# Reordering the three-way token split around the routing step, and a first gather that begins before the sample block's split is complete

A Trainium2 kernel in raw Bass, reviewed for correctness before it was run.

## The reference

~~~python
import jax, jax.numpy as jnp
from jax import lax
import numpy as np
D_MODEL = 1024
BATCH = 1
SEQ = 256
DEPTH = 1
DEC_BATCH = 1
DEC_SEQ = 32
PAST_LEN = 128
CHUNK = 64
D_MIX = D_MODEL
HGRN_WIDTH = D_MIX // 2
HGRN_KDIM = 128
HGRN_HEADS = HGRN_WIDTH // HGRN_KDIM
HGRN_VDIM = HGRN_WIDTH // HGRN_HEADS
CONV_CH = D_MIX - HGRN_WIDTH
CONV_WIDTH = 31
IN_COLS = 4 * HGRN_WIDTH + 2 * CONV_CH
N_EXPERTS = 32
TOP_K = 4
D_FF = D_MODEL
SWIGLU_LIMIT = 7.0
SWIGLU_ALPHA = 1.702
PLE_DIM = 256
MOE_BLOCK = 128
EPS = 1e-6
kernel_name = 'hybrid_hgrn2_conformer_moe_stream_step'
def _rmsnorm(x, g):
    x32 = x.astype(jnp.float32)
    y = x32 * lax.rsqrt(jnp.mean(x32 * x32, axis=-1, keepdims=True) + EPS)
    return y.astype(x.dtype) * g
def _layernorm(x, g, b):
    x32 = x.astype(jnp.float32)
    mu = jnp.mean(x32, axis=-1, keepdims=True)
    var = jnp.mean(jnp.square(x32 - mu), axis=-1, keepdims=True)
    return ((x32 - mu) * lax.rsqrt(var + EPS)).astype(x.dtype) * g + b
def _hgrn2_scan(q, logf, k, v, s0, chunk):
    bsz, t, h, _ = q.shape
    dv = v.shape[-1]
    n = t // chunk
    def to_chunks(a):
        return a.reshape(bsz, n, chunk, h, a.shape[-1]).transpose(1, 0, 3, 2, 4)
    causal = jnp.tril(jnp.ones((chunk, chunk), dtype=bool))[:, :, None]
    def step(s, xs):
        qc, gc, kc, vc = xs
        b = jnp.cumsum(gc, axis=2)
        decay = jnp.exp(jnp.where(causal, b[:, :, :, None, :] - b[:, :, None, :, :], -jnp.inf))
        scores = jnp.einsum('bhtk,bhsk,bhtsk->bhts', qc, kc, decay)
        o = jnp.einsum('bhts,bhsv->bhtv', scores, vc) + jnp.einsum('bhtk,bhkv->bhtv', qc * jnp.exp(b), s)
        b_last = b[:, :, -1:, :]
        s_new = jnp.exp(b_last[:, :, 0, :])[..., None] * s + jnp.einsum('bhsk,bhsv->bhkv', kc * jnp.exp(b_last - b), vc)
        return s_new, o
    s_fin, o = lax.scan(step, s0, (to_chunks(q), to_chunks(logf), to_chunks(k), to_chunks(v)))
    return o.transpose(1, 0, 3, 2, 4).reshape(bsz, t, h, dv), s_fin
def _moe(x2d, w_router, b_router, w_gate_up, b_gate_up, w_down, b_down):
    n_tok, d = x2d.shape
    logits = (x2d @ w_router + b_router).astype(jnp.float32)
    top_val, top_idx = lax.top_k(logits, TOP_K)
    gates = jax.nn.softmax(top_val, axis=-1).astype(x2d.dtype)
    n_assign = n_tok * TOP_K
    flat_e = top_idx.reshape(n_assign)
    order = jnp.argsort(flat_e)
    sorted_e = flat_e[order]
    tok = order // TOP_K
    counts = jnp.bincount(flat_e, length=N_EXPERTS)
    padded = ((counts + MOE_BLOCK - 1) // MOE_BLOCK) * MOE_BLOCK
    pad_end = jnp.cumsum(padded)
    pad_start = pad_end - padded
    grp_start = jnp.cumsum(counts) - counts
    dest = pad_start[sorted_e] + (jnp.arange(n_assign) - grp_start[sorted_e])
    n_blocks = -(-n_assign // MOE_BLOCK) + N_EXPERTS
    rows = n_blocks * MOE_BLOCK
    xs = jnp.zeros((rows, d), x2d.dtype).at[dest].set(x2d[tok])
    block_e = jnp.minimum(jnp.searchsorted(pad_end, jnp.arange(n_blocks) * MOE_BLOCK, side='right'), N_EXPERTS - 1)
    def expert_block(args):
        xb, e = args
        gu = xb @ w_gate_up[e] + b_gate_up[e]
        gate = jnp.minimum(gu[:, :D_FF], SWIGLU_LIMIT)
        up = jnp.clip(gu[:, D_FF:], -SWIGLU_LIMIT, SWIGLU_LIMIT)
        hid = (up + 1.0) * (gate * jax.nn.sigmoid(SWIGLU_ALPHA * gate))
        return hid @ w_down[e] + b_down[e]
    ys = lax.map(expert_block, (xs.reshape(n_blocks, MOE_BLOCK, d), block_e)).reshape(rows, d)
    w_sorted = gates.reshape(n_assign)[order]
    return jnp.zeros_like(x2d).at[tok].add(w_sorted[:, None] * ys[dest])
def _layer(x, pe, s0, conv_buf, chunk, lb, norm_mix, w_in, hgrn_norm, conv_w, conv_b, conv_ln_g, conv_ln_b,
           w_out, norm_ffn, w_router, b_router, w_gate_up, b_gate_up, w_down, b_down, w_ple, norm_ple, w_ple_gate):
    bsz, t, _ = x.shape
    h = _rmsnorm(x, norm_mix)
    proj = h @ w_in
    q, fz, inp, g, u_a, u_b = jnp.split(
        proj, [HGRN_WIDTH, 2 * HGRN_WIDTH, 3 * HGRN_WIDTH, 4 * HGRN_WIDTH, 4 * HGRN_WIDTH + CONV_CH], axis=-1)
    def heads(a):
        return a.astype(jnp.float32).reshape(bsz, t, HGRN_HEADS, -1)
    lb_h = lb.reshape(HGRN_HEADS, HGRN_KDIM)
    f = lb_h + (1.0 - lb_h) * jax.nn.sigmoid(heads(fz))
    o, s_new = _hgrn2_scan(heads(q), jnp.log(f), 1.0 - f, heads(inp), s0.astype(jnp.float32), chunk)
    o = _rmsnorm(o, hgrn_norm.reshape(HGRN_HEADS, HGRN_VDIM).astype(jnp.float32))
    o = o.reshape(bsz, t, HGRN_WIDTH).astype(x.dtype) * jax.nn.silu(g)
    u = u_a * jax.nn.sigmoid(u_b)
    upad = jnp.concatenate([conv_buf.astype(u.dtype), u], axis=1)
    c = lax.conv_general_dilated(upad, conv_w[:, None, :], window_strides=(1,), padding='VALID',
                                 dimension_numbers=('NWC', 'WIO', 'NWC'), feature_group_count=CONV_CH) + conv_b
    new_buf = upad[:, -(CONV_WIDTH - 1):]
    c = jax.nn.silu(_layernorm(c, conv_ln_g, conv_ln_b))
    x = x + jnp.concatenate([o, c], axis=-1) @ w_out
    x = x + _moe(_rmsnorm(x, norm_ffn).reshape(bsz * t, D_MODEL), w_router, b_router,
                 w_gate_up, b_gate_up, w_down, b_down).reshape(bsz, t, D_MODEL)
    x = x + jax.nn.sigmoid(_rmsnorm(x, norm_ple) @ w_ple_gate) * (pe @ w_ple)
    return x, s_new.astype(x.dtype), new_buf
def setup_inputs(seed: int = 0) -> dict:
    key = jax.random.key(seed)
    ks = jax.random.split(key, 32)
    f32 = jnp.float32
    def nrm(k, shape, scale):
        return jax.random.normal(k, shape, f32) * scale
    def gain(k, shape):
        return 1.0 + nrm(k, shape, 0.05)
    return {
        'x_prompt': nrm(ks[0], (BATCH, SEQ, D_MODEL), 1.0),
        'x_sample': nrm(ks[1], (DEC_BATCH, DEC_SEQ, D_MODEL), 1.0),
        'state_hgrn': nrm(ks[2], (DEPTH, DEC_BATCH, HGRN_HEADS, HGRN_KDIM, HGRN_VDIM), 0.5),
        'cache_conv': nrm(ks[3], (DEPTH, DEC_BATCH, CONV_WIDTH - 1, CONV_CH), 0.5),
        'p_prompt': nrm(ks[4], (DEPTH, BATCH, SEQ, PLE_DIM), 1.0),
        'p_sample': nrm(ks[5], (DEPTH, DEC_BATCH, DEC_SEQ, PLE_DIM), 1.0),
        'norm_mix': gain(ks[6], (DEPTH, D_MODEL)),
        'w_in': nrm(ks[7], (DEPTH, D_MODEL, IN_COLS), D_MODEL ** -0.5),
        'hgrn_lb_logits': nrm(ks[8], (DEPTH + 1, HGRN_WIDTH), 0.5),
        'hgrn_norm': gain(ks[9], (DEPTH, HGRN_WIDTH)),
        'conv_w': nrm(ks[10], (DEPTH, CONV_WIDTH, CONV_CH), CONV_WIDTH ** -0.5),
        'conv_b': nrm(ks[11], (DEPTH, CONV_CH), 0.01),
        'conv_ln_g': gain(ks[12], (DEPTH, CONV_CH)),
        'conv_ln_b': nrm(ks[13], (DEPTH, CONV_CH), 0.01),
        'w_out': nrm(ks[14], (DEPTH, D_MIX, D_MODEL), D_MIX ** -0.5),
        'norm_ffn': gain(ks[15], (DEPTH, D_MODEL)),
        'w_router': nrm(ks[16], (DEPTH, D_MODEL, N_EXPERTS), D_MODEL ** -0.5),
        'b_router': nrm(ks[17], (DEPTH, N_EXPERTS), 0.01),
        'w_gate_up': nrm(ks[18], (DEPTH, N_EXPERTS, D_MODEL, 2 * D_FF), D_MODEL ** -0.5),
        'b_gate_up': nrm(ks[19], (DEPTH, N_EXPERTS, 2 * D_FF), 0.01),
        'w_down': nrm(ks[20], (DEPTH, N_EXPERTS, D_FF, D_MODEL), D_FF ** -0.5),
        'b_down': nrm(ks[21], (DEPTH, N_EXPERTS, D_MODEL), 0.01),
        'w_ple': nrm(ks[22], (DEPTH, PLE_DIM, D_MODEL), PLE_DIM ** -0.5),
        'norm_ple': gain(ks[23], (DEPTH, D_MODEL)),
        'w_ple_gate': nrm(ks[24], (DEPTH, D_MODEL, D_MODEL), D_MODEL ** -0.5),
        'norm_final': gain(ks[25], (D_MODEL,)),
    }
def reference(x_prompt, x_sample, state_hgrn, cache_conv, p_prompt, p_sample, norm_mix, w_in, hgrn_lb_logits,
              hgrn_norm, conv_w, conv_b, conv_ln_g, conv_ln_b, w_out, norm_ffn, w_router, b_router, w_gate_up,
              b_gate_up, w_down, b_down, w_ple, norm_ple, w_ple_gate, norm_final):
    lb_all = jnp.cumsum(jax.nn.softmax(hgrn_lb_logits.astype(jnp.float32), axis=0), axis=0)
    bp = x_prompt.shape[0]
    s0_prompt = jnp.zeros((bp, HGRN_HEADS, HGRN_KDIM, HGRN_VDIM), jnp.float32)
    buf0_prompt = jnp.zeros((bp, CONV_WIDTH - 1, CONV_CH), x_prompt.dtype)
    sample_len = x_sample.shape[1]
    yp, ys = x_prompt, x_sample
    sp_list, cp_list, ss_list, cs_list = [], [], [], []
    for l in range(DEPTH):
        params = (norm_mix[l], w_in[l], hgrn_norm[l], conv_w[l], conv_b[l], conv_ln_g[l], conv_ln_b[l], w_out[l],
                  norm_ffn[l], w_router[l], b_router[l], w_gate_up[l], b_gate_up[l], w_down[l], b_down[l],
                  w_ple[l], norm_ple[l], w_ple_gate[l])
        yp, sp, cp = _layer(yp, p_prompt[l], s0_prompt, buf0_prompt, CHUNK, lb_all[l], *params)
        ys, ss, cs = _layer(ys, p_sample[l], state_hgrn[l], cache_conv[l], sample_len, lb_all[l], *params)
        sp_list.append(sp)
        cp_list.append(cp)
        ss_list.append(ss)
        cs_list.append(cs)
    y_prompt = _rmsnorm(yp, norm_final)
    y_sample = _rmsnorm(ys, norm_final)
    return (y_prompt, y_sample, jnp.stack(sp_list), jnp.stack(cp_list), jnp.stack(ss_list), jnp.stack(cs_list))
_drawn_inputs = setup_inputs
def setup_inputs(seed=0):
    import zlib
    import numpy as np
    out = dict(_drawn_inputs(seed))
    spreads = {}
    factors = {'b_gate_up': 8.0, 'b_down': 8.0, 'norm_ple': 7.537}
    for name, (base, spread) in spreads.items():
        noise = np.random.default_rng([zlib.crc32(name.encode()), seed]).standard_normal(out[name].shape)
        drawn = base * np.exp(spread * noise) if base else spread * noise
        out[name] = __import__('jax').numpy.asarray(drawn.astype(out[name].dtype))
    for name, factor in factors.items():
        out[name] = (out[name] * factor).astype(out[name].dtype)
    return out
~~~

## The kernel before

This version passed the check below.

Parts that the change does not touch are left out, as marked.

~~~python
from contextlib import ExitStack
import numpy as np
import concourse.bass as bass
from concourse import mybir
ALU = mybir.AluOpType
ACT = mybir.ActivationFunctionType
F32 = mybir.dt.float32
BF16 = mybir.dt.bfloat16
I32 = mybir.dt.int32
U32 = mybir.dt.uint32
AX = mybir.AxisListType.X
P = 128
D = 1024
DC = D // P
NB = 3
SEQ, DEC = 256, 32
T = SEQ + DEC
ROWS = [P, P, DEC]
H, KD = 4, 128
W = H * KD
CW = 31
PAD = CW - 1
UP = PAD + SEQ + PAD + DEC
CV = UP - PAD
CH = 32
NCH = T // CH
HALVES = [16, 8, 4, 2, 1]
NLEV = len(HALVES) + 1
E = 32
TOPK = 4
SLOTS = 64
PAIRS = E // 2
OVER = 4
LIST = 24
MORE = SEQ * TOPK // SLOTS + DEC * TOPK // SLOTS
RING = 6
UNIT = 4096
SLOTS_E = 9
PER = 12
BODY = 36
SMALL = 1080
EPS = 1e-6
LIMIT, ALPHA = 7.0, 1.702
TINY = 2.0 ** -64
C_ID, C_TRI, C_ONE, C_IOTA, C_MASK, C_EYE, C_OVER = 0, 128, 256, 384, 448, 640, 674
C_END = C_OVER + OVER * PAIRS
R_MIX, R_FFN, R_PLE, R_LB, R_CB, R_LG, R_LBI, R_HN, R_END = 0, 8, 16, 24, 32, 36, 40, 44, 48
R_XG = R_END + CW * H
# ... lines 49 to 91 left out
def program(nc, a, o):
    with ExitStack() as ctx:
        def sb(name, cols, dt=F32):
            return ctx.enter_context(nc.sbuf_tensor(name, [P, cols], dt))
        def sem(name):
            return ctx.enter_context(nc.semaphore(name))
        ps = ctx.enter_context(nc.psum_tensor("ps", [P, 8, 512], F32))
# ... lines 99 to 133 left out
        ARENA = 19088
# ... lines 135 to 144 left out
        U = blocks(U_flat, H)
# ... lines 146 to 157 left out
        A_Q = DC * T
        A_CONV = A_Q + 3 * H * T + H * UP
        A_QD = A_CONV + H * CV
        A_ST = A_QD + 2 * H * T + NB * W
# ... lines 162 to 198 left out
        ex(ARENA - UNIT - at2[0])
        selb = blocks(arena[:, 2 * D:2 * D + NB * P // 2].bitcast(BF16))
        oneh = arena[:, 2 * D + NB * P // 2:A_Q].bitcast(BF16)
        eye = cst[:, C_EYE:C_EYE + E + 2]
# ... lines 203 to 206 left out
        junk3, nfin = xs[:, 0:D], xs[:, D:2 * D]
        xsb = xs[:, :].bitcast(BF16).rearrange("p (b k n) -> p b k n", b=2, k=3)
        xssb = xs_s[:, :].bitcast(BF16)
        biasb = bias[:, :].bitcast(BF16)
        def pcol(at, n):
# ... lines 212 to 214 left out
        S = {n: sem(n) for n in (
# ... lines 216 to 226 left out
            "wexp", "msk_ready", "gat_ready", "pos_mm", "table_ready", "xs_h", "xs_rh", "xs_rh_s", "xs_m",
            "xs_rm", "xs_rm_s", "xs_l", "gT_mm", "wr_ready", "x2_lo", "x2_hi", "bias_ready", "zero_ready",
            "gw_zero",
            "unit_done", "oneh_ready", "sel_cur", "sel_ready", "selg_cur", "selg_ready",
            "gath_mm", "gath_ev",
            "xt3_mm", "xt_ev", "gate_ready", "sig_ready", "up_ready", "gs_ready", "hid_ready", "hidt_mm",
            "hidt_ev", "y_ev", "gw_mm", "gw_ev", "comb_mm", "comb_add",
# ... lines 234 to 245 left out
        GROUPS = [1, 0, 5, 4, 2, 3]
        PROJ_DONE = [4, 8, 15, 16, 19, 22]
        O_BANK = (0, 6, 7)
        UP_BANK = (1, 2, 6, 7)
        LAST_BANK = (0, 1, 2, 3, 6, 7)
        T3_BANK = (4, 5, 0, 1, 2, 3)
        PG_BANK = (4, 5, 6, 7, 0, 1)
        GATE_ORDER = (0, 2, 1)
        PL_BANK = (4, 4, 4, 3, 2, 7)
        PL_ORDER = (0, 2, 1, 3, 4, 5)
        X_BANK = ((1, 2), (5, 6), 7)
        ROW_OF = [(a["x_prompt"], 0), (a["x_prompt"], P), (a["x_sample"], 0)]
        @block.sync
        def _(sp):
# ... lines 260 to 329 left out
            for n in range(2):
                sp.wait_ge(S["unit_done"], steps * PER + (n + 1 - SLOTS_E))
                sp.dma_start((gate0, gate1)[n], a["w_ple_gate"][0, :, n * W:(n + 1) * W].rearrange(
                    "(c p) n -> p c n", p=P)).then_inc(S[f"gate_in{n}"], 16)
            sp.wait_ge(S["gath_mm"], steps * 2 + 2)
            sp.dma_start(nfin, a["norm_final"].rearrange("(o n) -> o n", o=1).broadcast_to([P, D])
                         ).then_inc(S["nfin_in"], 16)
# ... lines 337 to 342 left out
        def _(pe):
            mm, tr = nc.tensor.matmul, nc.tensor.transpose
            pe.wait_ge(S["id_in"], 16)
            pe.wait_ge(S["mix_in"], 16)
# ... lines 347 to 376 left out
            ROUND = (0, 3, 4, 5, 6, 7)
# ... lines 378 to 383 left out
            def columns(u, part=range(4)):
                w = slot(u).rearrange("p (c n) -> p c n", c=DC)
                for cc in part:
                    if u == 0 and cc == 0:
                        pe.wait_ge(S["w_in_head"], 16)
                    elif cc == (2 if u == 0 else 0):
                        pe.wait_ge(full[u], 16)
                    bank = free_bank(4 * u + cc if u < 2 else 8 + 2 * cc + (u - 2))
                    for k in range(DC):
                        t = mm(ps[:, bank, 0:T], w[:, k, cc * P:(cc + 1) * P], hT[:, k, :],
                               start=(k == 0), stop=(k == DC - 1))
                    t.then_inc(S["proj_mm"], 1)
            def row_block(src, w, b, bank, ks, last, w_from=0):
                for k in ks:
                    if b < 2:
                        t = mm(ps[:, bank, :], src[:, k, b * P:(b + 1) * P], w[:, k - w_from, :],
                               start=(k == 0), stop=(k == last), skip_group_check=True)
                    else:
                        for q in range(4):
                            t = mm(ps[q * DEC:(q + 1) * DEC, bank, 0:P], src[:, k, SEQ:T],
                                   w[:, k - w_from, q * P:(q + 1) * P], start=(k == 0), stop=(k == last),
                                   tile_position=(0, q * DEC), skip_group_check=True)
                return t
            def level(l):
# ... lines 408 to 417 left out
                for i in range(NCH):
                    b, j = divmod(i, 4)
                    for h in range(H):
                        t = mm(out[j * CH:(j + 1) * CH, b, h, :], h4(lks)[:, h, i * CH:(i + 1) * CH],
                               h4(lqs)[:, h, i * CH:(i + 1) * CH], start=True, stop=True,
                               tile_position=(0, j * CH))
                t.then_inc(S["lev_mm"], 1)
# ... lines 425 to 468 left out
            def updates(b):
                for h in range(H):
                    for i in chunks_of[b]:
                        j = i % 4
                        t = mm(ps[:, UP_BANK[j], h * KD:(h + 1) * KD],
                               KdT[j * CH:(j + 1) * CH, b, h * KD:(h + 1) * KD],
                               v[j * CH:(j + 1) * CH, b, h * KD:(h + 1) * KD], start=True, stop=True,
                               tile_position=(j * CH, 0), skip_group_check=True)
                t.then_inc(S["um_mm"], 1)
            def outputs(b):
                oo = ps[:, O_BANK[b], :]
                for h in range(H):
                    for i in chunks_of[b]:
                        j = i % 4
                        if i > 0:
                            state = ahead[i] if i < NCH - 1 else Ss
                            mm(oo[j * CH:(j + 1) * CH, h * KD:(h + 1) * KD], h4(Qd)[:, h, i * CH:(i + 1) * CH],
                               state[:, h * KD:(h + 1) * KD], start=(h == 0), stop=False,
                               tile_position=(0, j * CH), skip_group_check=True)
                for h in range(H):
                    for i in chunks_of[b]:
                        j = i % 4
                        pm = score[j * CH:(j + 1) * CH, b, h, :]
                        t = mm(oo[j * CH:(j + 1) * CH, h * KD:(h + 1) * KD], pm,
                               v[j * CH:(j + 1) * CH, b, h * KD:(h + 1) * KD],
                               start=(i == 0 and h == 0), stop=True,
                               tile_position=(j * CH, j * CH), skip_group_check=True)
                t.then_inc(S["o_mm"], 1)
            updates(0)
# ... lines 498 to 526 left out
            def sample_rows(ks):
                for k in ks:
                    for q in range(4):
                        lo = q % 2 * 2 * P
                        t = mm(ps[q * DEC:(q + 1) * DEC, X_BANK[2], 0:2 * P], mixT[:, k, SEQ:T],
                               wout[q // 2][:, k, lo:lo + 2 * P], start=(k == 0), stop=(k == DC - 1),
                               tile_position=(0, q * DEC), skip_group_check=True)
                return t
            def out_first(b, halves=range(2)):
# ... lines 536 to 554 left out
            for cc in range(H):
                pe.wait_ge(S["conv_ready"], cc + 1)
                t = mm(ps[:, 3, 0:T], ones, cacc[:, cc, 0:T], start=(cc == 0), stop=(cc == H - 1))
                if cc == 1:
                    per_layer(0)
# ... lines 560 to 563 left out
            for cc in range(H):
                pe.wait_ge(S["csq_ready"], cc + 1)
                t = mm(ps[:, 3, 0:T], ones, csq[:, cc, :], start=(cc == 0), stop=(cc == H - 1))
            t.then_inc(S["var_mm"], 1)
            pe.wait_ge(S["pl_ready"], 2)
# ... lines 569 to 571 left out
            TB = ((3, 4), (1, 2), (5, 6))
            def turn_rows(b):
                n = ROWS[b]
                pe.wait_ge(S["x2_ready"], (2, 4, 5)[b])
                if b == 0:
                    pe.wait_ge(S["pl_ready"], 4)
                for c in range(DC):
                    t = tr(ps[:, TB[b][c // 4], (c % 4) * n:(c % 4 + 1) * n],
                           X2[0:n, b, c * P:(c + 1) * P], cs(C_ID, n, n))
                    if c % 4 == 3:
                        t.then_inc(S["xt2_mm"], 1)
            def router(b):
                n = ROWS[b]
                pe.wait_ge(S["x2_lo"], b + 1)
                pe.wait_ge(S["x2_hi"], b + 1)
                for k in range(DC):
                    t = mm(ps[0:n, 3, b * E:(b + 1) * E], hT[:, k, b * P:b * P + n], wr[:, k * E:(k + 1) * E],
                           start=(k == 0), stop=(k == DC - 1))
                t.then_inc(S["lg_mm"], 1)
            for b in range(2):
                pe.wait_ge(S["mixc_ready"], b + 1)
                for n in range(2):
                    row_block(mixT, wout[n], b, X_BANK[b][n], range(4, DC), DC - 1).then_inc(S["out_mm"], 1)
            turn_rows(0)
            pe.wait_ge(S["mixc_ready"], 3)
            sample_rows(range(4, DC)).then_inc(S["out_mm"], 1)
            turn_rows(1)
            pe.wait_ge(S["wr_ready"], 1)
            router(0)
            turn_rows(2)
            router(1)
            router(2)
            per_layer(4)
            pe.wait_ge(S["msk_ready"], 1)
            mm(ps[:, 0, 0:4 * E], tri, msk4, start=True, stop=False, skip_group_check=True)
            for b2 in range(NB):
                t = mm(ps[:, 0, (b2 + 1) * E:4 * E].rearrange("p (b e) -> p b e", e=E), ones,
                       msk[:, b2, :].unsqueeze(1).broadcast_to([P, NB - b2, E]),
                       start=False, stop=(b2 == NB - 1), skip_group_check=True)
            t.then_inc(S["pos_mm"], 1)
            per_layer(5)
            G, PP, QQ = 0, 4, 6
            def gather(j):
                pe.wait_ge(S["sel_ready"], j + 1)
                for n in range(2):
                    cols = slice(n * 512, (n + 1) * 512)
                    for b in range(2):
                        for k in range(3):
                            mm(ps[:, PP + n, :], selb[:, b, :], xsb[:, b, k, cols],
                               start=(b == 0 and k == 0), stop=False)
                    mm(ps[:, PP + n, :], selb[0:96, 2, :], xssb[0:96, cols],
                       start=False, stop=True).then_inc(S["gath_mm"], 1)
            def turn_tokens(j):
                for n in range(2):
                    pe.wait_ge(S["gath_ev"], j * 2 + (n + 1))
                    for c in range(4 * n, 4 * n + 4):
                        lo = 256 * (c // 2) + c % 2
                        t = tr(ps[:, PP + n, (c % 4) * P:(c % 4 + 1) * P], gath[:, lo:lo + 255:2], ident)
                    t.then_inc(S["xt3_mm"], 1)
            pe.wait_ge(S["xs_l"], NB)
            gather(0)
            turn_tokens(0)
            pe.wait_ge(S["gat_ready"], 1)
            for b in range(NB):
                t = tr(ps[0:E, 6, b * P:b * P + ROWS[b]], gat[0:ROWS[b], b, :], cs(C_ID, ROWS[b], ROWS[b]))
            t.then_inc(S["gT_mm"], 1)
            pe.wait_ge(S["bd_in"], 16)
            pe.wait_ge(S["bias_ready"], 1)
            def combine(j, b):
                if b == 0:
                    pe.wait_ge(S["gw_ev"], j + 1)
                    pe.wait_ge(S["y_ev"], j * 2 + 2)
                for n in range(2):
                    if b:
                        pe.wait_ge(S["comb_add"], j * 5 + (n + 1))
                    mm(ps[:, QQ + n, :], gw[:, b * P:(b + 1) * P],
                       ybuf[:, n * 512:(n + 1) * 512], start=True, stop=True).then_inc(S["comb_mm"], 1)
            def combine_sample(j):
                pe.wait_ge(S["comb_add"], j * 5 + 4)
                for n in range(2):
                    for q in range(4):
                        t = mm(ps[q * DEC:(q + 1) * DEC, QQ + 1, n * P:(n + 1) * P], gw[:, SEQ:T],
                               ybuf[:, n * 512 + q * P:n * 512 + (q + 1) * P], start=True, stop=True,
                               tile_position=(0, q * DEC), skip_group_check=True)
                t.then_inc(S["comb_mm"], 1)
            def step(j, body, at):
                pe.wait_ge(S["oneh_ready"], j + 1)
                for e in range(2):
                    for g in range(2):
                        for h in range(2):
                            lo = g * D + h * 512
                            mm(ps[h * 64:h * 64 + 64, G + 2 * e + g, :], oneh[0:96, e * 64:e * 64 + 64],
                               biasb[0:96, lo:lo + 512], start=True, stop=False,
                               tile_position=(0, h * 64), skip_group_check=True)
                def landed(k):
                    u = at + k
                    pe.wait_ge(landed_in[u % SLOTS_E], body(u % SLOTS_E) + 16 * (u // SLOTS_E + 1))
                def gate_up(k):
                    landed(k)
                    e, kk = divmod(k, 4)
                    w = place_of(at + k).rearrange("p (c n) -> p c n", c=2)
                    for c in range(2):
                        for g in range(2):
                            for h in range(2):
                                lo = g * D + h * 512
                                t = mm(ps[h * 64:h * 64 + 64, G + 2 * e + g, :],
                                       xT[:, 2 * kk + c, e * 64:e * 64 + 64], w[:, c, lo:lo + 512],
                                       start=False, stop=(kk == 3 and c == 1),
                                       tile_position=(0, h * 64), skip_group_check=True)
                    t.then_inc(S["unit_done"], 1)
                def turn_hidden(e):
# ... lines 683 to 687 left out
                def down(k):
# ... lines 689 to 691 left out
                    for c in range(4):
                        for n in range(2):
                            t = mm(ps[n * 64:n * 64 + 64, PP + e, :],
                                   hidT[:, c, half * 64:half * 64 + 64], w[:, c, n * 512:(n + 1) * 512],
                                   start=(half == 0 and c == 0), stop=(half == 1 and c == 3),
                                   tile_position=(0, n * 64), skip_group_check=True)
                    t.then_inc(S["unit_done"], 1)
                pe.wait_ge(S["xt_ev"], j * 2 + 2)
                gate_up(0)
                gate_up(1)
                pe.wait_ge(S["y_ev"], j * 2 + 2)
                gather(j + 1)
                gate_up(2)
                combine(j, 0)
# ... lines 706 to 737 left out
            def ending(steps):
                pe.wait_ge(S["gw_ev"], steps + 1)
                pe.wait_ge(S["y_ev"], steps * 2 + 2)
                def last_combine(b):
                    for n in range(2):
                        bank = LAST_BANK[2 * b + n]
                        if b < 2:
                            t = mm(ps[:, bank, :], gw[:, b * P:(b + 1) * P], ybuf[:, n * W:(n + 1) * W],
                                   start=True, stop=True)
                        else:
                            for q in range(4):
                                t = mm(ps[q * DEC:(q + 1) * DEC, bank, 0:P], gw[:, SEQ:T],
                                       ybuf[:, n * W + q * P:n * W + (q + 1) * P], start=True, stop=True,
                                       tile_position=(0, q * DEC))
                        t.then_inc(S["comb_mm"], 1)
# ... lines 753 to 785 left out
        def _(act):
# ... lines 787 to 813 left out
            ROUND = (0, 3, 4, 5, 6, 7)
# ... lines 815 to 925 left out
            act.wait_ge(S["out_done"], 64)
            act.dma_start(ybuf[0:E, :], a["b_down"][0]).then_inc(S["bd_in"], 16)
            def high(b):
                act.wait_ge(S["xn2_ready"], b + 1)
                n = ROWS[b]
                out = xsb[:, b, 0, :] if b < 2 else xssb[0:DEC, :]
                fn(out, X2[0:n, b, :], ACT.Copy, scale=rstd[0:n, b:b + 1]).then_inc(S["xs_h"], 1)
            def middle(b):
                act.wait_ge(*((S["xs_rh"], b + 1) if b < 2 else (S["xs_rh_s"], 1)))
                if b < 2:
                    copy(xsb[:, b, 1, :], xn2[:, b, :]).then_inc(S["xs_m"], 1)
                else:
                    copy(xssb[DEC:2 * DEC, :], xn2[DEC:2 * DEC, b, :]).then_inc(S["xs_m"], 1)
            def low(b):
                act.wait_ge(*((S["xs_rm"], b + 1) if b < 2 else (S["xs_rm_s"], 1)))
                if b < 2:
                    copy(xsb[:, b, 2, :], xn2[:, b, :]).then_inc(S["xs_l"], 1)
                else:
                    copy(xssb[2 * DEC:3 * DEC, :], xn2[2 * DEC:3 * DEC, b, :]).then_inc(S["xs_l"], 1)
            def tokens_hi(b):
                n = ROWS[b]
                act.wait_ge(S["xt2_mm"], 2 * b + 2)
                copy(hT[:, 4:8, b * P:b * P + n], ps[:, ((3, 4), (1, 2), (5, 6))[b][1], 0:4 * n].rearrange(
                    "p (c t) -> p c t", c=4)).then_inc(S["x2_hi"], 1)
            def square_of(b):
                act.wait_ge(S["x2_ready"], (2, 4, 5)[b])
                square(1, b, junk2)
            square_of(0)
            root(1, 0)
            high(0)
            middle(0)
            square_of(1)
            low(0)
            root(1, 1)
            tokens_hi(0)
            tokens_hi(1)
            square_of(2)
            root(1, 2)
            tokens_hi(2)
            high(1)
            high(2)
            middle(1)
            middle(2)
            low(1)
            act.wait_ge(S["top_ready"], 1)
            for b in range(NB):
                fn(wts[:, b, :], top[:, b, 0:TOPK], ACT.Exp, bias=ntop[:, b:b + 1],
                   accum_out=wsum[:, b:b + 1]).then_inc(S["wexp"], 1)
            per_layer(4)
            low(2)
            def copy_gathered(j):
                for n in range(2):
                    act.wait_ge(S["gath_mm"], j * 2 + (n + 1))
                    copy(gath[:, n * 512:(n + 1) * 512], ps[:, 4 + n, :]).then_inc(S["gath_ev"], 1)
            per_layer(5)
            copy_gathered(0)
            act.wait_ge(S["gT_mm"], 1)
            act.wait_ge(S["gw_zero"], 1)
            copy(gw[0:E, :], ps[0:E, 6, 0:T]).then_inc(S["gw_ev"], 1)
            def step(j):
                copy_gathered(j + 1)
                for n in range(2):
                    act.wait_ge(S["gate_ready"], j * 2 + (n + 1))
                    fn(sgm, gbuf, ACT.Sigmoid, scale=ALPHA).then_inc(S["sig_ready"], 1)
                    act.wait_ge(S["hidt_mm"], j * 2 + (n + 1))
                    copy(hidT,
                         ps[:, 6 + n, :].rearrange("p (c s) -> p c s", c=4)).then_inc(S["hidt_ev"], 1)
                for e in range(2):
                    act.wait_ge(S["unit_done"], j * PER + 10 + 2 * e)
                    rows = slice(e * 64, e * 64 + 64)
                    copy(ybuf[rows, 0:512], ps[0:64, 4 + e, :])
                    copy(ybuf[rows, 512:D], ps[64:P, 4 + e, :]).then_inc(S["y_ev"], 1)
            with act.Fori(0, PAIRS) as j:
                step(j)
            act.wait_ge(S["table_ready"], 1)
            n_more = act.value_load(tbl[0:1, 0:1], min_val=0, max_val=MORE)
            with act.If(n_more > 0):
                with act.Fori(0, n_more) as i:
                    step(i + PAIRS)
            steps = n_more + PAIRS
            for b in range(NB):
                act.wait_ge(S["comb_add"], steps * 5 + (2 * b + 2))
                square(2, b, junk3)
            for b in range(NB):
                root(2, b)
            def gate_rows(b, n):
                act.wait_ge(S["pg_mm"], 2 * GATE_ORDER.index(b) + n + 1)
                bank = PG_BANK[2 * b + n]
                if b < 2:
                    ins = fn(sg[:, b, n * W:(n + 1) * W], ps[:, bank, :], ACT.Sigmoid, scale=rstd[:, b:b + 1])
                else:
# ... lines 1017 to 1069 left out
        def _(dve):
            V = nc.vector
# ... lines 1072 to 1135 left out
            def exponents(l):
# ... lines 1137 to 1142 left out
                c, e = (x.rearrange("p (i t) -> p i t", t=2 * m) for x in (cf, lev))
                middle = c[:, :, m - 1:m].broadcast_to([P, H * T // (2 * m), m])
                V.tensor_tensor(e[:, :, 0:m], middle, c[:, :, 0:m], ALU.subtract)
                V.tensor_tensor(e[:, :, m:2 * m], c[:, :, m:2 * m], middle, ALU.subtract
                                ).then_inc(S["lev_neg"], 1)
            def level_q(l):
# ... lines 1149 to 1343 left out
            def tokens_lo(b):
                n = ROWS[b]
                dve.wait_ge(S["xt2_mm"], 2 * b + 1)
                V.tensor_copy(hT[:, 0:4, b * P:b * P + n],
                              ps[:, (3, 1, 5)[b], 0:4 * n].rearrange("p (c t) -> p c t", c=4)
                              ).then_inc(S["x2_lo"], 1)
            def high_off(b):
                n = ROWS[b]
                high = xsb[:, b, 0, :] if b < 2 else xssb[0:DEC, :]
                out, done = (xn2[:, b, :], "xs_rh") if b < 2 else (xn2[DEC:2 * DEC, b, :], "xs_rh_s")
                dve.wait_ge(S["xn2_ready"], b + 1)
                dve.wait_ge(S["xs_h"], b + 1)
                V.scalar_tensor_tensor(out=out, in0=X2[0:n, b, :], scalar=rstd[0:n, b:b + 1], in1=high,
                                       op0=ALU.mult, op1=ALU.subtract).then_inc(S[done], 1)
            def middle_off(b):
                dve.wait_ge(S["xs_m"], b + 1)
                if b < 2:
                    V.tensor_tensor(xn2[:, b, :], xn2[:, b, :], xsb[:, b, 1, :], ALU.subtract
                                    ).then_inc(S["xs_rm"], 1)
                else:
                    rows = slice(DEC, 2 * DEC)
                    V.tensor_tensor(xn2[2 * DEC:3 * DEC, b, :], xn2[rows, b, :], xssb[rows, :], ALU.subtract
                                    ).then_inc(S["xs_rm_s"], 1)
            residual(0, 0)
            residual(0, 1)
            dve.wait_ge(S["out_done"], 64)
            V.memset(gw[E:2 * E, :], 0.0)
            V.memset(gw[2 * E:P, :], 0.0).then_inc(S["gw_zero"], 1)
            mean(1, 0)
            V.memset(ybuf[E:2 * E, :], 0.0).then_inc(S["y_ev"], 1)
            over_mean(0)
            V.memset(ybuf[2 * E:P, :], 0.0).then_inc(S["y_ev"], 1)
            zero_rest(lg[:, 2, :])
            high_off(0)
            residual(1, 0)
            residual(1, 1)
            middle_off(0)
            tokens_lo(0)
            mean(1, 1)
            residual_sample()
            over_mean(1)
            tokens_lo(1)
            mean(1, 2)
            tokens_lo(2)
            over_mean(2)
            high_off(1)
            high_off(2)
            middle_off(1)
            dve.wait_ge(S["lg_mm"], NB)
            for b in range(NB):
                n = ROWS[b]
                ins = V.scalar_tensor_tensor(out=lg[0:n, b, :], in0=ps[0:n, 3, b * E:(b + 1) * E],
                                             scalar=rstd[0:n, b:b + 1], in1=brow[0:n, :],
                                             op0=ALU.mult, op1=ALU.add)
            link(ins)
            for b in range(NB):
                ins = V.max(top[:, b, :], lg[:, b, :])
            link(ins)
            V.tensor_scalar(ntop, top[:, :, 0], -1.0, None, ALU.mult).then_inc(S["top_ready"], 1)
            for b in range(NB):
                ins = V.max_index(topi[:, b, :], top[:, b, :], lg[:, b, :])
            link(ins)
            link(V.tensor_copy(topf, topi))
            chosen = selg.rearrange("p b (k e) -> p b k e", k=TOPK)
            link(V.tensor_tensor(chosen, cs(C_IOTA, E).unsqueeze(1).unsqueeze(1).broadcast_to([P, NB, TOPK, E]),
                                 topf[:, :, 0:TOPK].unsqueeze(3).broadcast_to([P, NB, TOPK, E]), ALU.is_equal))
            link(V.tensor_reduce(msk, chosen.rearrange("p b k e -> p b e k"), AX, ALU.add))
            zero_rest(msk[:, 2, :]).then_inc(S["msk_ready"], 1)
            middle_off(2)
            dve.wait_ge(S["pos_mm"], 1)
            link(V.scalar_tensor_tensor(out=htmp, in0=ps[:, 0, 0:NB * E].rearrange("p (b e) -> p b e", b=NB),
                                        scalar=1.0, in1=msk, op0=ALU.add, op1=ALU.mult))
            link(V.tensor_scalar(posm[:, :, 0:E], htmp, -1.0, None, ALU.add))
            V.tensor_copy(posm[DEC:2 * DEC, 2, 0:E], posm[0:DEC, 2, 0:E])
            link(V.tensor_copy(posm[2 * DEC:3 * DEC, 2, 0:E], posm[0:DEC, 2, 0:E]))
            link(V.tensor_copy(cnt, ps[:, 0, NB * E:NB * E + E]))
            iota_s = cs(C_IOTA, SLOTS).unsqueeze(1).broadcast_to([P, NB * 2, SLOTS])
            def per_slot(x):
                return x.rearrange("p b e -> p (b e)").unsqueeze(2).broadcast_to([P, NB * 2, SLOTS])
            def columns_of(pair2, x):
                return x[:, :, bass.ds(pair2, 2)]
            def place(out, pair2, offset):
                if offset is None:
                    return V.tensor_copy(out, columns_of(pair2, posm))
                return V.tensor_scalar(out, columns_of(pair2, posm), offset, None, ALU.subtract)
            FIRST = 0
            def select(j, pair2, offset):
                if pair2 is not FIRST:
                    dve.wait_ge(S["gath_mm"], j * 2)
                place(cur, pair2, offset).then_inc(S["sel_cur"], 1)
                dve.wait_ge(S["sel_cur"], j + 1)
                V.tensor_tensor(selb.rearrange("p b (e s) -> p (b e) s", e=2), iota_s, per_slot(cur),
                                ALU.is_equal).then_inc(S["sel_ready"], 1)
            def select_bias(j, pair2):
                V.tensor_copy(oneh[0:96, :].rearrange("p (e s) -> p e s", e=2),
                              eye[0:96, bass.ds(pair2, 2)].unsqueeze(2).broadcast_to([96, 2, SLOTS])
                              ).then_inc(S["oneh_ready"], 1)
            def weigh(j, pair2, offset):
                place(curg, pair2, offset)
                V.tensor_copy(curw, columns_of(pair2, gat)).then_inc(S["selg_cur"], 1)
                dve.wait_ge(S["selg_cur"], j * 2 + 1)
                sel = selg.rearrange("p b (e s) -> p (b e) s", e=2)
                V.tensor_tensor(sel, iota_s, per_slot(curg), ALU.is_equal).then_inc(S["selg_cur"], 1)
                dve.wait_ge(S["selg_cur"], j * 2 + 2)
                V.tensor_tensor(sel, sel, per_slot(curw), ALU.mult).then_inc(S["selg_ready"], 1)
            def tokens_out(j, e):
                slots = slice(e * 64, e * 64 + 64)
                for n in range(2):
                    dve.wait_ge(S["xt3_mm"], j * 2 + (n + 1))
                    ins = V.tensor_tensor(xT[:, 4 * n:4 * n + 4, slots],
                                          ps[:, 4 + n, :].rearrange("p (c s) -> p c s", c=4)[:, :, slots],
                                          by_token(R_XG + 4 * n, 4, 64), ALU.mult)
                ins.then_inc(S["xt_ev"], 1)
            select(0, FIRST, None)
            select_bias(0, 0)
            dve.wait_ge(S["wexp"], NB)
            link(V.reciprocal(wsum, wsum))
            link(V.tensor_tensor(wts, wts, wsum.unsqueeze(2).broadcast_to([P, NB, TOPK]), ALU.mult))
            link(V.tensor_tensor(chosen, chosen, wts.unsqueeze(3).broadcast_to([P, NB, TOPK, E]), ALU.mult))
            link(V.tensor_reduce(gat, chosen.rearrange("p b k e -> p b e k"), AX, ALU.add))
            zero_rest(gat[:, 2, :]).then_inc(S["gat_ready"], 1)
            tokens_out(0, 0)
            tokens_out(0, 1)
            link(V.tensor_tensor(pmax, cnt[:, 0:E:2], cnt[:, 1:E:2], ALU.max))
            for b in range(OVER):
                ins = V.tensor_scalar(over[:, b * PAIRS:(b + 1) * PAIRS], pmax, float(SLOTS * (b + 1)), None,
                                      ALU.is_gt)
            link(ins)
            link(V.tensor_reduce(lst[:, 0:1], over, AX, ALU.add))
            V.tensor_copy(tbl[:, 0:1], lst[:, 0:1])
            link(V.tensor_tensor(over, over, cs(C_OVER, OVER * PAIRS), ALU.mult))
            for r in range(LIST // 8):
                link(V.max(lst[:, 8 * r:8 * r + 8], over))
                if r < LIST // 8 - 1:
                    link(V.match_replace(over, lst[:, 8 * r:8 * r + 8], over, 0.0))
            link(V.tensor_scalar(lcode, lst, -1.0, float(OVER * PAIRS), ALU.mult, ALU.add))
            link(V.tensor_scalar(lblk, lcode, float(PAIRS), None, ALU.is_ge))
            for q in range(2, OVER + 1):
                link(V.scalar_tensor_tensor(out=lblk, in0=lcode, scalar=float(PAIRS * q), in1=lblk,
                                            op0=ALU.is_ge, op1=ALU.add))
            link(V.scalar_tensor_tensor(out=lcode, in0=lblk, scalar=-float(PAIRS), in1=lcode,
                                        op0=ALU.mult, op1=ALU.add))
            link(V.tensor_scalar(lblk, lblk, float(SLOTS), float(SLOTS), ALU.mult, ALU.add))
            V.tensor_scalar(tbl[:, 1:1 + LIST], lcode, 2.0, None, ALU.mult).then_inc(S["table_ready"], 1)
            dve.wait_ge(S["pl_mm"], 6)
            link(V.memset(xdec, 0.0))
            dve.wait_ge(S["table_ready"], 1)
            first = dve.value_load(tbl[0:1, 1:2], min_val=0, max_val=E - 2)
            place(posm[:, :, E:E + 2], first, lblk[:, 0:1])
            link(V.tensor_copy(eye[0:96, E:E + 2], eye[0:96, bass.ds(first, 2)]))
            def step(j, this, following):
                select(j + 1, *following)
                dve.wait_ge(S["unit_done"], j * PER + 1)
                select_bias(j + 1, following[0])
                weigh(j, *this)
                add_outputs(j, 0)
                def clamp(e):
# ... lines 1501 to 1612 left out
INS = ["x_prompt", "x_sample", "state_hgrn", "cache_conv", "p_prompt", "p_sample", "norm_mix", "w_in",
# ... lines 1614 to 1616 left out
OUTS = [(1, SEQ, D), (1, DEC, D), (1, 1, H, KD, KD), (1, 1, PAD, W), (1, 1, H, KD, KD), (1, 1, PAD, W)]
def kernel(**inputs):
    import concourse.bacc as bacc
    from concourse.bass_utils import run_bass_kernel_spmd
    nc = bacc.Bacc("TRN2", target_bir_lowering=False, num_devices=1, dynamic_dma_scratch_size=1024)
    arrays, aps, outs = {}, {}, []
    given = {n: np.ascontiguousarray(inputs[n]) for n in INS}
    given["consts"] = constants()
    for name, x in given.items():
        arrays[f"in_{name}"] = x
        aps[name] = nc.dram_tensor(f"in_{name}", x.shape, mybir.dt.from_np(x.dtype), kind="ExternalInput").ap()
    for i, shape in enumerate(OUTS):
        outs.append(nc.dram_tensor(f"out_{i}", shape, F32, kind="ExternalOutput").ap())
# ... lines 1630 to 1633 left out
~~~

## The change

The routing chain (logits, top-k, mask, positions, first selection) is the critical path before the expert loop. The change moves work that routing does not need out of its way: the split of prompt block 1 and of the sample block on the vector engine, and two copies on the scalar engine that ran ahead of the softmax exponentials. The first gather gets its own function. It accumulates the two prompt blocks into both banks once they are split and selected, then waits for the sample block only before the last matmul of each bank.

~~~diff
--- before.py
+++ after.py
@@ -610,8 +610,20 @@
                        start=False, stop=(b2 == NB - 1), skip_group_check=True)
             t.then_inc(S["pos_mm"], 1)
             per_layer(5)
             G, PP, QQ = 0, 4, 6
+            def first_gather():
+                pe.wait_ge(S["xs_l"], 2)
+                pe.wait_ge(S["sel_ready"], 1)
+                for n in range(2):
+                    for b in range(2):
+                        for k in range(3):
+                            mm(ps[:, PP + n, :], selb[:, b, :], xsb[:, b, k, n * W:(n + 1) * W],
+                               start=(b == 0 and k == 0), stop=False)
+                pe.wait_ge(S["xs_l"], NB)
+                for n in range(2):
+                    mm(ps[:, PP + n, :], selb[0:96, 2, :], xssb[0:96, n * W:(n + 1) * W],
+                       start=False, stop=True).then_inc(S["gath_mm"], 1)
             def gather(j):
                 pe.wait_ge(S["sel_ready"], j + 1)
                 for n in range(2):
                     cols = slice(n * 512, (n + 1) * 512)
@@ -627,10 +639,9 @@
                     for c in range(4 * n, 4 * n + 4):
                         lo = 256 * (c // 2) + c % 2
                         t = tr(ps[:, PP + n, (c % 4) * P:(c % 4 + 1) * P], gath[:, lo:lo + 255:2], ident)
                     t.then_inc(S["xt3_mm"], 1)
-            pe.wait_ge(S["xs_l"], NB)
-            gather(0)
+            first_gather()
             turn_tokens(0)
             pe.wait_ge(S["gat_ready"], 1)
             for b in range(NB):
                 t = tr(ps[0:E, 6, b * P:b * P + ROWS[b]], gat[0:ROWS[b], b, :], cs(C_ID, ROWS[b], ROWS[b]))
@@ -964,14 +975,14 @@
             tokens_hi(2)
             high(1)
             high(2)
             middle(1)
-            middle(2)
-            low(1)
             act.wait_ge(S["top_ready"], 1)
             for b in range(NB):
                 fn(wts[:, b, :], top[:, b, 0:TOPK], ACT.Exp, bias=ntop[:, b:b + 1],
                    accum_out=wsum[:, b:b + 1]).then_inc(S["wexp"], 1)
+            middle(2)
+            low(1)
             per_layer(4)
             low(2)
             def copy_gathered(j):
                 for n in range(2):
@@ -1386,10 +1397,8 @@
             mean(1, 2)
             tokens_lo(2)
             over_mean(2)
             high_off(1)
-            high_off(2)
-            middle_off(1)
             dve.wait_ge(S["lg_mm"], NB)
             for b in range(NB):
                 n = ROWS[b]
                 ins = V.scalar_tensor_tensor(out=lg[0:n, b, :], in0=ps[0:n, 3, b * E:(b + 1) * E],
@@ -1408,9 +1417,10 @@
             link(V.tensor_tensor(chosen, cs(C_IOTA, E).unsqueeze(1).unsqueeze(1).broadcast_to([P, NB, TOPK, E]),
                                  topf[:, :, 0:TOPK].unsqueeze(3).broadcast_to([P, NB, TOPK, E]), ALU.is_equal))
             link(V.tensor_reduce(msk, chosen.rearrange("p b k e -> p b e k"), AX, ALU.add))
             zero_rest(msk[:, 2, :]).then_inc(S["msk_ready"], 1)
-            middle_off(2)
+            high_off(2)
+            middle_off(1)
             dve.wait_ge(S["pos_mm"], 1)
             link(V.scalar_tensor_tensor(out=htmp, in0=ps[:, 0, 0:NB * E].rearrange("p (b e) -> p b e", b=NB),
                                         scalar=1.0, in1=msk, op0=ALU.add, op1=ALU.mult))
             link(V.tensor_scalar(posm[:, :, 0:E], htmp, -1.0, None, ALU.add))
@@ -1454,8 +1464,9 @@
                                           ps[:, 4 + n, :].rearrange("p (c s) -> p c s", c=4)[:, :, slots],
                                           by_token(R_XG + 4 * n, 4, 64), ALU.mult)
                 ins.then_inc(S["xt_ev"], 1)
             select(0, FIRST, None)
+            middle_off(2)
             select_bias(0, 0)
             dve.wait_ge(S["wexp"], NB)
             link(V.reciprocal(wsum, wsum))
             link(V.tensor_tensor(wts, wts, wsum.unsqueeze(2).broadcast_to([P, NB, TOPK]), ALU.mult))
~~~

## The check

The check is the build for the chip, then a run in the instruction-level simulator with its race detector on. The run must end, and the outputs must be finite and agree with the reference within bounds. The ways it can end:

A. it passes
B. a data race: two accesses to the same memory (SBUF, PSUM or DRAM) that nothing orders, a PSUM bank conflict among them
C. a semaphore race: a wait that different increments can meet, or an increment or clear that is not ordered with a wait and can change what the wait sees
D. deadlock or hang: instructions wait on each other for ever, whether the build finds the cycle, the simulator stops, or the run times out
E. NaN or inf turns up in an output or on the way
F. wrong values: finite, but they differ from the reference by more than the check allows
G. a read of memory that was never written or still holds another tile's data, or an access out of bounds
H. the build refuses the kernel: no space, an operand or instruction that the hardware rules do not allow, or a check of the builder such as low-precision accumulation
I. the chip stops the program with an error

## The review, before the run

**Deadlock is the first risk, because three in-order queues were reordered against each other.**
- ACT runs `high(1)`, `high(2)`, `middle(1)`, then waits `top_ready`. `middle(1)` needs `xs_rh` 2 from `high_off(1)`, which still precedes DVE's wait on `lg_mm`.
- `top_ready` needs `lg_mm` 3. The routers need `x2_lo`/`x2_hi` 3, and every `tokens_lo`/`tokens_hi` comes earlier in its queue.
- After `msk_ready`, `high_off(2)` needs `xs_h` 3 and `middle_off(1)` needs `xs_m` 2. Both are raised before ACT's wait on `top_ready`.
- ACT then runs `middle(2)` (needs `xs_rh_s` 1) and `low(1)` (needs `xs_rm` 2). DVE supplies both before it waits on `pos_mm`.
- `pos_mm` needs only `msk_ready` and earlier PE work. `select(0, FIRST, None)` skips the `gath_mm` wait.
- `middle_off(2)` needs `xs_m` 3 from `middle(2)`, which needs nothing from PE's gather. ACT's `low(2)` follows, giving `xs_l` 3.
- PE waits `xs_l` 2, `sel_ready` 1, `xs_l` 3. No edge returns from the gather to any of these. No cycle.

**Counts.**
- `xs_h`, `xs_m` and `xs_l` are each raised only by ACT, still in order b = 0, 1, 2. A PE wait for `xs_l` 2 therefore means `low(0)` and `low(1)`.
- `first_gather` raises `gath_mm` twice, bank 4 then bank 5. `copy_gathered(0)` (1, 2), `select(1)` (2) and later `j * 2` waits keep their meaning.
- `xs_rh_s` and `xs_rm_s` are raised once each.

**Reads of `xsb` and `xssb`.**
- At `xs_l` 2, the six slices `xsb[:, b, k]` are complete. `low(1)` follows `middle_off(1)`, which follows `middle(1)`, `high_off(1)` and `high(1)` through semaphores.
- The gather reads `xssb` only after `xs_l` 3. ACT may write it during the prompt matmuls, but it is a view of `xs_s`, not of `xs`.

**`xn2`.**
- The in-place `middle_off(1)` follows `high_off(1)` through `xs_rh` and `xs_m`. `middle_off(2)` follows `high_off(2)` through `xs_rh_s` and `xs_m`. No bare same-engine read-after-write appears.
- `xn2[32:64, 2]` now stays live across `htmp`, `posm`, `cnt`, `cur` and `selb`. If one of these shared its columns, the old `low(2)`, unordered with those DVE writes, would already have raced.
- The same argument covers `lg`, `top`, `selg` and `msk` against `xn2[:, 1]`, which the old `low(1)` read concurrently.

**Lost transitive ordering.**
- DVE used to enter routing having seen `xs_m` 2; now it has seen `xs_h` 2. That still covers ACT's `tokens_hi(2)`, `square_of(2)` and `root(1, 2)`.
- Only `high(2)` and `middle(1)` may now overlap routing. They touch `X2`, `rstd`, `xn2`, `xsb` and `xssb`, none of which the routing code writes.

**PSUM.**
- The gather may now start while ACT evacuates `per_layer(4)`. That is bank 2 by `PL_BANK`, while the gather uses banks 4 and 5.
- Earlier readers of banks 4 and 5 (`tokens_hi(0)`, `tokens_lo(2)`) are closed by the router's waits.
- Bank 2 is reused in `step(0)`. PE still waits `xs_l` 3 first, and `low(2)` is still after `per_layer(4)`. Bank 7 is closed by `gath_ev`.
- Two groups are open at once, but in different banks. The Trainium skill's PSUM page says `first_mm` clears only the output's own 2 KiB bank, so bank 5's start leaves bank 4's partial sum alone.
- Each bank gets one start, one stop and the same matmul order as before, so the numerics are unchanged. The `n * W` columns equal the old `n * 512`.

**Exponentials.** `wts` and `wsum` depend on `top_ready` only. DVE still waits `wexp` 3.

**Least trust:** the SP loads in the omitted lines, which might reuse `xn2` columns on a signal that used to imply `middle_off(2)`. `low(2)` reads the same columns later, so any signal that was safe before must already follow `low(2)`, and hence `middle_off(2)`. The two open groups without `skip_group_check` come second.

A 0.90, B 0.03, C 0.01, D 0.02, E 0.005, F 0.01, G 0.01, H 0.01, I 0.005

Forecast: A.

## The result

The version failed with a data race.

~~~text
RaceCondition: Single-core race (core 0)
READ(small) without proper synchronization with prior op WRITE(small) which is DVE instruction #327, but this READ is only synchronized with DVE instructions through #326.
Prior Instruction I-3919 : DVE Reciprocal wait:S[nsqrt]>=6 out=[dt.float32@small_set+61:[[1080, 128], [1, 1]]] in=[dt.float32@small_set+61:[[1080, 128], [1, 1]]]  update:S[xn2_ready]++1
Current Instruction I-3926 : DVE TensorScalarPtr out=[dt.float32@small_set+183:[[1080, 32], [1, 32]]] in=[dt.float32@ps_set+1600:[[4096, 32], [1, 32]], dt.float32@small_set+61:[[1080, 32], [1, 1]], dt.float32@small_set+63:[[1080, 32], [1, 32]]] op0=AluOpType.mult reverse0=False op1=AluOpType.add reverse1=False apply_transpose=False is_tensor_scalar_addr=False is_scalar_tensor_tensor=True is_tensor_tensor_scan=False negate_second_output=False  update:S[dve]++1
~~~

## The repair

A later version passed the same check. Against the failing version:

~~~diff
--- before.py
+++ after.py
@@ -1392,18 +1392,19 @@
             tokens_lo(0)
             mean(1, 1)
             residual_sample()
             over_mean(1)
             tokens_lo(1)
             mean(1, 2)
             tokens_lo(2)
             over_mean(2)
             high_off(1)
+            dve.wait_ge(S["xn2_ready"], NB)
             dve.wait_ge(S["lg_mm"], NB)
             for b in range(NB):
                 n = ROWS[b]
                 ins = V.scalar_tensor_tensor(out=lg[0:n, b, :], in0=ps[0:n, 3, b * E:(b + 1) * E],
                                              scalar=rstd[0:n, b:b + 1], in1=brow[0:n, :],
                                              op0=ALU.mult, op1=ALU.add)
             link(ins)
             for b in range(NB):
                 ins = V.max(top[:, b, :], lg[:, b, :])
~~~

## Why

**The fault.** Moving `high_off(2)` and `middle_off(1)` below the logits, top-k and mask code took away the only waits that ordered a vector-engine read after an earlier vector-engine write.

The read is in the logits loop: `scalar=rstd[0:n, b:b + 1]`. The tool's current instruction takes PSUM at `ps_set+1600`. That is 3 × 512 + 64, so bank 3 at column 2 × E, and it covers 32 partitions. This is the loop's trip b = 2, and its scalar at `small_set+61` is `rstd[0:32, 2:3]`.

The write is the `DVE Reciprocal` on that same column. It waits on `S[nsqrt]>=6` and raises `xn2_ready`. Its helper's body is left out. The numbers fit the end of `over_mean(2)`: from I-3919, `high_off(1)` gives two waits and one operation, then come the `lg_mm` wait and three logits operations, and the third is I-3926.

**What ordered it before.** Three facts covered the column, all from the two moved calls:
- `high_off(2)` ran `dve.wait_ge(S["xn2_ready"], b + 1)`, a wait for 3.
- It also waited for `xs_h` 3, raised by `high(2)`, which itself waits for `xn2_ready` 3.
- `middle_off(1)` waited for `xs_m` 2, raised by `middle(1)`, which follows `high(2)` in the scalar queue.

**What was left after the change.**
- `high_off(1)` waits for `xn2_ready` 2 and `xs_h` 2. These reach the second reciprocal and `high(1)`, not the third reciprocal.
- `dve.wait_ge(S["lg_mm"], NB)` reaches the routers, and through `x2_lo` 3 it reaches `tokens_lo(2)`. That call stands directly before `over_mean(2)`.

This fits "only synchronized with DVE instructions through #326": #326 would be the copy of `tokens_lo(2)` and #327 the reciprocal. That reading is an inference, since `over_mean` is not printed. Trips b = 0 and b = 1 stay covered by the waits in `high_off(0)` and `high_off(1)`, so b = 2 is the one reported.

**The repair.** It is one line, `dve.wait_ge(S["xn2_ready"], NB)`, before the wait on `lg_mm`. NB is 3, and the third increment belongs to the reciprocal the message names, so the wait means that write is complete. This cures the fault: it is a real wait on the producer's completion, placed ahead of all three logits operations. It cannot block its own producer, because the reciprocal comes earlier in the same queue. The wait for 3 inside `high_off(2)` still stands later and is already met by then.

The repair contains nothing else. It keeps every move, those of `high_off(2)` and `middle_off(1)` among them. The repaired version passed with `first_gather()`, the later `middle(2)` and `low(1)`, and the postponed `middle_off(2)`, so these are not the cause.

**Not settled.** The failing run stopped at its first race, so it gives no values. Whether the simulated logits would have been wrong is not run.

## On a chip

Harm on a chip looks unlikely here but is not shown. The Trainium skill's page "VectorE: DVE Perf Modes" says a per-partition scalar that the preceding `tensor_reduce` wrote, read with no semaphore, came back stale in every trial, and also that one intervening vector operation removed it. Here `high_off(1)` and the first two logits operations stand between the write and the read; if the value were stale after all, the sample block's logits would be scaled wrongly.

## The review in hindsight

The review asked the right question under "Lost transitive ordering" and answered only half of it. It wrote: "Only `high(2)` and `middle(1)` may now overlap routing. They touch `X2`, `rstd`, `xn2`, `xsb` and `xssb`, none of which the routing code writes."

Two things were assumed there. Only scalar-engine work was taken to lose its ordering, so the vector engine's own earlier writes were treated as ordered by the queue. And routing was checked for what it writes, not for what it reads.

The printed code showed both. The logits loop reads `scalar=rstd[0:n, b:b + 1]` for b = 2. The helper `high_off` runs `dve.wait_ge(S["xn2_ready"], b + 1)` before its own read of `rstd`, and the routing code calls `link(ins)`, whose body is left out, between dependent vector operations, which suggests that this kernel does not leave a vector read after a vector write to queue order. Listing the waits inside the moved `high_off(2)` and asking which later line needed `xn2_ready` 3 would have found the fault.

The review did apply the same-engine rule, with "No bare same-engine read-after-write appears", but only to `xn2`. Its findings on deadlock, counts and banks agree with the repaired version's pass.

## What to carry to other kernels

When a call is moved later, list every wait inside it. For each wait, find the lines it used to precede that read or overwrite what the wait stood for; a helper's wait can protect code after the helper as well.

Count the engine's own earlier writes among the things a wait protects: for a read after a write, program order on one vector queue does not satisfy the race detector. When block b's wait moves out from ahead of a loop over all blocks, check the loop's trip for block b, which here was the last.
